# A change to a kernel

A Trainium2 kernel in raw Bass. Each change is traced through the code before it is run; then its result is given, and at the end why.

## The inputs

From the reference program:

~~~python
D_MODEL = 1024
BATCH = 1
SEQ = 256
DEPTH = 1
GRID_W = 64
CTX_LEN = 256
EPS = 1e-6
N_MOD = 6
SGU_WIDTH = 1024
SGU_CHUNK = 128
SGU_GROUPS = 8
SGU_GROUP_DIM = SGU_WIDTH // SGU_GROUPS
GLA_HEADS = 4
GLA_KEY_DIM = D_MODEL // 2
GLA_VAL_DIM = D_MODEL
GLA_HEAD_K = GLA_KEY_DIM // GLA_HEADS
GLA_HEAD_V = GLA_VAL_DIM // GLA_HEADS
GLA_RANK = 16
GLA_GATE_NORMALIZER = 16.0
GLA_CHUNK = 64
D_FF = 2816
CONV_K = 3
IN_SPLITS = (SGU_WIDTH, SGU_WIDTH, GLA_KEY_DIM, GLA_VAL_DIM, D_MODEL, D_MODEL, GLA_KEY_DIM, GLA_VAL_DIM, 2 * GLA_RANK)
D_IN = sum(IN_SPLITS)
OFF_KVG = sum(IN_SPLITS[:6])
DEPTH_2 = 2
N_MIXERS = 2
N_META = 16
GDN_HEADS = 8
GDN_HEAD_DIM = 128
GDN_WIDTH = GDN_HEADS * GDN_HEAD_DIM
GDN_CONV = 4
CHUNK = 64
META_PAD = (-N_META) % CHUNK
SC_WIDTH = D_MODEL
SC_CONV = 3
FFN_CONV = 3
N_LAYERS_A = (DEPTH_2 + 1) // 2
N_LAYERS_B = DEPTH_2 // 2
ALPHA = (2.0 * DEPTH_2) ** 0.25
BETA_INIT = (8.0 * DEPTH_2) ** -0.25
LN_EPS = 1e-5
RMS_EPS = 1e-6
L2_EPS = 1e-6
def setup_inputs(seed=0):
    out = dict(first_inputs(seed))
    for name, value in second_inputs(seed + 1).items():
        if name != "x":
            out[name + "_2"] = value
    return out
def setup_inputs(seed=0):
    import zlib
    import numpy as np
    out = dict(_drawn_inputs(seed))
    spreads = {}
    factors = {'c_ctx': 3.712,
     'b_ada': 4.296,
     'sgu_ln_g': 7.745,
     'sgu_ln_b': 64.0,
     'sgu_b': 3.903,
     'gla_b2': 8.0,
     'gla_norm_g': 4.202,
     'ffn_conv_b': 8.0,
     'a_norm_2': 22.965}
    for name, (base, spread) in spreads.items():
        noise = np.random.default_rng([zlib.crc32(name.encode()), seed]).standard_normal(out[name].shape)
        drawn = base * np.exp(spread * noise) if base else spread * noise
        out[name] = __import__('jax').numpy.asarray(drawn.astype(out[name].dtype))
    for name, factor in factors.items():
        out[name] = (out[name] * factor).astype(out[name].dtype)
    return out
~~~

## The kernel

This version passes the check below. Parts that the changes do not touch are left out, as marked.

~~~python
from contextlib import ExitStack
import numpy as np
import concourse.bass as bass
from concourse import mybir
F32 = mybir.dt.float32
F32R = mybir.dt.float32r
I32 = mybir.dt.int32
ALU = mybir.AluOpType
ACT = mybir.ActivationFunctionType
ds = bass.ds
P = 128
D = 1024
KD = D // P
N1 = 256
META = 16
N2 = META + N1
FF = 2816
KF = FF // P
HG, DK, DV = 4, 128, 256
RANK = 16
GC = 64
GRID = 64
HN = 8
# ... lines 24 to 26 left out
CHUNKS = [(0, 128), (128, 128), (256, 16)]
# ... lines 28 to 54 left out
def bass_two_blocks(nc, a, out):
    ctx = ExitStack()
    with ctx:
        base = nc.sbuf_base + (-nc.sbuf_base) % 64
        where = [base]
        def at(name, shape, offset, dt=F32):
            return nc.alloc_sbuf_tensor_at(name, shape, dt, offset=offset)
# ... lines 62 to 74 left out
        ident = sb("ident", [P, P])
        averages = sb("averages", [P, 4, P])
        over_d, over_dv, over_dh, ones = (averages[:, i] for i in range(4))
# ... lines 78 to 100 left out
        sq = sb("sq", [P, KD, N2])
        arena = where[0]
# ... lines 103 to 163 left out
        qkv = at("qkv", [P, 24, N2], arena)
        ksq = at("ksq", [P, HN, N2], arena + 26112)
        qg = at("qg", [P, HN, N2], arena + 34816)
        sz = at("sz", [P, HN, N2], arena + 43520)
        osq2 = at("osq2", [P, HN, N2], arena)
        convc = at("convc", [P, 4, N2], arena + 43520)
        on = at("on", [P, HN, N2], arena + 52224)
        conva = at("conva", [P, 4, N2], arena + 52224)
        s2 = at("s2", [P, HN, P], arena + 60928)
        sel = at("sel", [HN, HN, P], arena + 65024)
        tok = at("tok", [HN, 10, N2], arena + 69120)
# ... lines 175 to 180 stand in the diff
        pick = at("pick", [P, HN, HN], arena + 82240)
        cb = []
        for c, (_, cn) in enumerate(CHUNKS):
            B = {}
            if c < 2:
# ... lines 186 to 203 left out
        banks = [ctx.enter_context(nc.psum_tensor(f"bank{i}", [P, 512], F32)) for i in range(8)]
# ... lines 205 to 207 left out
        hi_ready, lo_ready, unit_used, banks_free = sems("hi_ready lo_ready unit_used banks_free")
# ... lines 209 to 231 left out
        conv4_seq, conv4_done, conv4_act = sems("conv4_seq conv4_done conv4_act")
        ba_done, tok_act, gcum_ready, tok_ready, tokx_done, toks_ready = sems(
            "ba_done tok_act gcum_ready tok_ready tokx_done toks_ready")
        qsq_ready, qss_done, qstd_ready, bc_done, bc_used = sems("qsq_ready qss_done qstd_ready bc_done bc_used")
# ... lines 236 to 241 left out
        onorm_sq, onorm_done, onorm_ms, onorm_std, onorm_r, ob2_done, on_used, sz_ready = sems(
            "onorm_sq onorm_done onorm_ms onorm_std onorm_r ob2_done on_used sz_ready")
        out_ready, stored = sems("out_ready stored")
        RMS_CTX, RMS_X, RMS_F, RMS_END, LN0 = 0, 1, 2, 3, 4
        S_X, S_GU, S_O, S_MERGED, S_F, S_H, S_ON, S_LN0, S_LN1, S_U, S_LN2 = range(11)
        whole = (a_hi, a_lo)
        half0 = (a_hi[:, :, 0:N1], a_lo[:, :, 0:N1])
# ... lines 249 to 254 stand in the diff
        G_ROWS, K_TOK, K_K, K_Q, V_TOK = range(5)
        def stage_banks(c, stage):
            b = 4 + 2 * ((5 * c + stage) % 2)
            return (b, b + 1)
        INV = [(0, (1, 2)), (3, (4, 5)), (6, (7,))]
# ... lines 260 to 270 left out
        def _(sp):
# ... lines 272 to 278 left out
            small(ident[:], a["ident"], first_in)
# ... lines 280 to 380 left out
        def _(pool):
# ... lines 382 to 384 left out
            pool.sem_inc(banks_free, SLOTS)
# ... lines 386 to 404 left out
            pool.wait_ge(pre_used, K_K + 1)
            pool.tensor_tensor(uu, mt, levels[:, 0].unsqueeze(1).broadcast_to([P, HN, P]), ALU.mult).then_inc(uu_pool, 1)
            pool.wait_ge(uu_pool, 1)
            pool.tensor_tensor(uu, ident[:].unsqueeze(1).broadcast_to([P, HN, P]), uu, ALU.subtract).then_inc(uu_pool, 1)
# ... lines 409 to 419 left out
        def _(pe):
            mm = nc.tensor.matmul
            def three(dst, pairs):
                n = 0
                last = 3 * len(pairs) - 1
# ... lines 425 to 441 left out
            def lin(name, n, ops, split=None, to=None, its=None, tiles=None):
                u0, t0 = UNIT0[name], TILE0[name]
                if to:
                    gather_first(to)
                def tile(it, s):
                    pe.wait_ge(lo_ready, it * 4 + (u0 + s + 1))
                    pe.wait_ge(banks_free, it * 4 + (t0 + s + 1))
                    m = 0
                    for k in range(KD):
                        if s == 0 and split is not None:
                            pe.wait_ge(split_ready, 8 * split + k + 1)
                        for w_, x_ in ((w_hi, ops[0]), (w_hi, ops[1]), (w_lo, ops[0])):
                            ins = mm(banks[s][:, 0:n], w_[:, s, k], x_[:, k, 0:n], start=(m == 0), stop=(m == 3 * KD - 1))
                            m += 1
                    ins.then_inc(unit_used, 1)
                    if to and s >= 2:
                        for i in ((0, 1), (2,))[s - 2]:
                            gather(to, it * 4 + i)
                if tiles:
                    for t in range(*tiles):
                        tile(t // SLOTS, t % SLOTS)
                    return
                with pe.Fori(*(its or (0, TILES_OF[name] // 4))) as it:
                    for s in range(SLOTS):
                        tile(it, s)
            def lin_tokens(name, tiles, pair=None):
                u0, t0 = UNIT0[name], TILE0[name]
                def two(it, s):
                    pe.wait_ge(lo_ready, it * 4 + (u0 + s + 2))
                    pe.wait_ge(banks_free, it * 4 + (t0 + s + 2))
                    for t in range(tiles):
                        dst = banks[s + t * 2 // tiles][:, 256 * (t % (tiles // 2)):][:, 0:256] \
                            .rearrange("p (u m) -> p u m", u=2)
                        tk = slice(t * P, t * P + P)
# ... lines 476 to 488 left out
            def down(i, n, to):
# ... lines 490 to 492 left out
                with pe.Fori(0, 2) as it:
                    for j in range(4):
                        pe.wait_ge(banks_free, it * 4 + (t0 + j + 1))
# ... lines 496 to 561 left out
            def scores(d):
# ... lines 563 to 569 left out
                for blk in range(2):
                    e, l = GC * d, GC * (1 - d)
                    tk = slice(blk * P, (blk + 1) * P)
# ... lines 573 to 590 left out
            def states(d):
                pe.wait_ge(kt_ready, 4 * d + 4)
                pe.wait_ge(banks_free, out_of("w_v"))
# ... lines 594 to 603 left out
            def outputs():
# ... lines 605 to 607 left out
                for blk in range(2):
                    for hh in range(HG):
                        for half in range(2):
                            c0, col = ((hh % 2) * 2 + half) * P, hh * DV + half * P
# ... lines 612 to 649 left out
            for b in range(2):
                pe.wait_ge(osq_ready, b + 1)
                for hh in (2 * b, 2 * b + 1):
                    for half in range(2):
                        ins = mm(banks[4 + b][:, (hh % 2) * N1:(hh % 2 + 1) * N1], over_dv, osq[:, hh, half],
# ... lines 655 to 665 left out
            lin("a_in", N2, whole, S_H, its=(0, 6))
            pe.wait_ge(gdn_in, 96)
            for j in range(2):
                for k in range(KD):
                    ins = mm(banks[6 + j][0:HN, 0:N2], wba[:, k, j * HN:(j + 1) * HN], h[:, k],
                             start=(k == 0), stop=(k == KD - 1))
                ins.then_inc(ba_done, 1)
            def head_rows(bank, src, n0, n1, done):
                for hh in range(HN):
                    ins = mm(banks[bank][0:HN, n0:n1], pick[:, hh], src[:, hh, n0:n1], start=(hh == 0), stop=(hh == HN - 1))
# ... lines 676 to 703 stand in the diff
                            pe.wait_ge(vb_ready, last_c + 1)
                        else:
                            pe.wait_ge(pre_used, 4 * last_c + last + 1)
                    for heads, dst in octet(stage_banks(c, stage), P if stage in (K_TOK, V_TOK) else cn, cn):
                        for i in range(4):
                            hh = heads.start + i
                            if stage == G_ROWS:
                                ins = mm(dst[:, i], sel[:, hh, 0:cn], tok[:, 1, tk], start=True, stop=True)
                            elif stage in (K_TOK, V_TOK):
                                ins = nc.tensor.transpose(dst[:, i], qkv[:, (8 if stage == K_TOK else 16) + hh, tk], ident[:])
                            else:
# ... lines 715 to 725 stand in the diff
                    for i in range(heads.stop - heads.start):
                        ins = nc.tensor.transpose(dst[:, i], cb[c][src][0:cn, heads.start + i], ident[0:cn, 0:cn])
                ins.then_inc(dst_sem, 1)
            def wait_flip(n):
                pe.wait_ge(u_ready_act, n + 1)
# ... lines 731 to 737 left out
            for lv in range(1, LOG2P):
                now = [c for c in range(3) if (lv, c) in STEP]
                before = {c: STEP[lv - 1, c] if lv > 1 else None for c in now}
                for c in now:
                    cn, B, i = CHUNKS[c][1], cb[c], STEP[lv, c]
# ... lines 743 to 747 left out
                    for heads, dst in octet((INV[c][0],), cn // 2, cn):
                        for hh in range(HN):
                            ins = mm(dst[:, hh].rearrange("p (n b) -> p n b", b=2 ** lv), B[f"ml{lv % 2}"][0:cn, hh],
                                     firsts(B["tt"][0:cn], lv)[:, hh], start=True, stop=True)
                    ins.then_inc(y_done, 1)
                for c in now:
                    cn, B, i = CHUNKS[c][1], cb[c], STEP[lv, c]
# ... lines 755 to 757 left out
                    for heads, dst in octet((INV[c][0],), cn // 2, cn):
                        for hh in range(HN):
                            ins = mm(dst[:, hh], B["uu"][0:cn, hh], B["yy"][0:cn, hh], start=True, stop=True)
# ... lines 761 to 765 left out
            def w_t(c):
                cn, B = CHUNKS[c][1], cb[c]
                if c == 2:
                    pe.wait_ge(wt_ready, 1)
                for heads, dst in octet((4, 5), cn, P):
                    for i in range(4):
                        hh = heads.start + i
                        ins = mm(dst[:, i], B["kbeg"][0:cn, hh], B["uu"][0:cn, hh], start=True, stop=True)
                ins.then_inc(wt_done, 1)
            for c, (c0, cn) in enumerate(CHUNKS):
                B, tk = cb[c], slice(c0, c0 + cn)
# ... lines 777 to 782 stand in the diff
                        hh = heads.start + i
                        ins = mm(dst[:, i], B["uu"][0:cn, hh], B["vb"][0:cn, hh], start=True, stop=(c == 0))
                        if c:
                            ins = mm(dst[:, i], B["tt"][:, hh], s2[:, hh], start=False, stop=True)
                ins.then_inc(vn_done, 1)
                if c < 2:
# ... lines 789 to 795 stand in the diff
                    pe.wait_ge(ov_taken, c)
                if c < 2:
                    for heads, dst in octet((6, 7), P, P):
                        for i in range(4):
                            hh = heads.start + i
                            ins = mm(dst[:, i], B["kdc"][0:cn, hh], vnew[0:cn, hh], start=True, stop=True)
                for heads, dst in octet((2, 3), cn, P):
                    for i in range(4):
                        hh = heads.start + i
                        ins = mm(dst[:, i], vnew[0:cn, hh], B["qkd"][0:cn, hh], start=True, stop=(c == 0))
                        if c:
                            ins = mm(dst[:, i], s2[:, hh], qg[:, hh, tk], start=False, stop=True)
                ins.then_inc(ov_done, 1)
            pe.wait_ge(onorm_sq, 3)
            head_rows(5, osq2, N1, N2, onorm_done)
            pe.wait_ge(onorm_r, 1)
            for i in range(4):
                if i >= 2:
                    pe.wait_ge(on_used, i - 1)
                for j in range(2):
                    ins = mm(banks[6 + i % 2][:, j * N1:(j + 1) * N1], sel[:, 2 * i + j], tok[:, 5, 0:N1], start=True, stop=True)
# ... lines 817 to 825 stand in the diff
            down(1, N2, mean("down1"))
            ln_norm(LN0 + 1)
            lin("b_cx", N2, whole, S_LN1)
            lin("b_b", N2, whole)
            lin("b_out", N2, (u_hi, u_lo), S_U, mean("b_out"))
            ln_norm(LN0 + 2)
            lin("up2", N2, whole, S_LN2)
# ... lines 833 to 835 left out
        def _(act):
            act_n = [0]
            def link(ins):
                act_n[0] += 1
                ins.then_inc(act_seq, 1)
                act.wait_ge(act_seq, act_n[0])
            def fn(out_, in_, f, **kw):
                return nc.scalar.activation(out_, in_, f, **kw)
            def round_unit(u, s):
                act.wait_ge(landed[s], u * 4 + 16 - 4 * s)
                fn(w_hi[:, s], w_raw[:, s], ACT.Copy).then_inc(hi_ready, 1)
            def lin(name, evac, its=None, after=None):
                u0 = UNIT0[name]
                with act.Fori(*(its or (0, TILES_OF[name] // 4))) as it:
                    for s in range(SLOTS):
                        act.wait_ge(unit_used, it * 4 + (u0 + s + 1))
                        if evac is not None:
                            evac(it * 4 + s, s)
                        round_unit(it * 4 + (u0 + s + 4), s)
                        if after is not None:
                            after(it * 4 + s)
# ... lines 857 to 885 left out
            def square_after(name):
                def after(t):
                    act.wait_ge(banks_free, t + (TILE0[name] + 5))
                    fn(sq[:, ds(t, 1), 0:N1], x[:, ds(t, 1)], ACT.Square).then_inc(sq_ready, 1)
                return after
            def root(i, n, e):
                act.wait_ge(ms_ready, i + 1)
                c0, bank = (N1, 4) if i == RMS_CTX else (0, 5)
                fn(rstd[:, c0:c0 + n], banks[bank][:, 0:n], ACT.Sqrt, bias=eps6[:, e:e + 1]).then_inc(std_ready, 1)
# ... lines 895 to 899 left out
            for k in range(KD):
                fn(sq[:, k, 0:N1], ctxt[:, k], ACT.Square).then_inc(sq_ready, 1)
# ... lines 902 to 906 left out
            def mod_rows(j):
# ... lines 908 to 910 left out
                fn(modrow[:, j % 2], banks[6 + j % 2][0:2, :], ACT.Copy).then_inc(modrow_ready, 1)
# ... lines 912 to 932 left out
            fn(wlr_hi[:], wlr[:], ACT.Copy).then_inc(wlr_ready, 1)
            lin("w_k", lambda t, s: fn(k1[:, ds(t, 1)], banks[s][:, :].unsqueeze(1), ACT.Copy).then_inc(banks_free, 1))
            def units(name, evac, a_, b_):
                u0 = UNIT0[name]
                for u in range(a_, b_):
                    act.wait_ge(unit_used, u0 + u + 1)
                    evac(u, u % SLOTS)
                    round_unit(u0 + u + 4, u % SLOTS)
            act.wait_ge(lr_done, 1)
            fn(lrs[:], banks[6][0:96, :], ACT.Copy).then_inc(lr_hi, 1)
            act.wait_ge(w2_in, 96)
            fn(w2s[:], w2[:], ACT.Copy).then_inc(w2_ready, 1)
            act.wait_ge(c_in, 16)
            fn(csil[:], csil[:], ACT.Silu).then_inc(csil_ready, 1)
            lin("w_q", lambda t, s: fn(q1[:, ds(t, 1)], banks[s][:, 0:N1].unsqueeze(1), ACT.Copy, scale=DK ** -0.5)
                .then_inc(banks_free, 1))
# ... lines 949 to 952 left out
            def evac_v(t, s):
                if s % 2 == 0:
                    return
                for b, dst in ((s - 1, vx), (s, vc)):
                    fn(dst[:, :, (t - 1) * P:(t + 1) * P], banks[b][:, :].rearrange("p (t m) -> p t m", t=2), ACT.Copy) \
                        .then_inc(banks_free, 1)
            def evac_vs(t, s):
                if s % 2 == 0:
                    return
                for b in range(2):
                    fn(vs[:, b, (t - 1) * P:(t + 1) * P], banks[s - 1 + b][:, 0:2 * P], ACT.Gelu).then_inc(banks_free, 1)
            def evac_u(t, s):
                fn(gu[:, t], banks[s][:, 0:N1], ACT.Gelu).then_inc(banks_free, 1)
            def evac_r(t, s):
                fn(sr[:, t], banks[s][:, 0:N1], ACT.Silu).then_inc(banks_free, 1)
            def powers(d):
# ... lines 969 to 971 left out
                last = flat[:, :, :, GC - 1] if d == 0 else flat[:, :, :, 0]
                fn(dec[:, d], last, ACT.Exp, scale=1 / 16).then_inc(exps_ready, 1)
# ... lines 974 to 976 left out
            def keys(d, blks):
                for blk in blks:
# ... lines 979 to 981 left out
                    fn(spare_hi[:, 2 * blk:2 * blk + 2], banks[4 + blk % 2][:, :].rearrange("p (h k) -> p h k", h=2),
                       ACT.Copy).then_inc(kt_ready, 1)
# ... lines 984 to 1030 left out
            lin("w_ga", lambda t, s: fn(ga[:, ds(t, 1)], banks[s][:, 0:N1].unsqueeze(1), ACT.Sigmoid).then_inc(banks_free, 1))
            lin("w_gb", lambda t, s: fn(gb[:, ds(t, 1)], banks[s][:, 0:N1].unsqueeze(1), ACT.Sigmoid).then_inc(banks_free, 1))
            split(S_O, half0[0], o1[:].rearrange("p h v t -> p (h v) t"), ob_ready, 0)
            lin("w_br_a", None)
            def round_merged(t):
                act.wait_ge(merged, t + 1)
                fn(half1[0][:, ds(t, 1)], gb[:, ds(t, 1)], ACT.Copy).then_inc(split_hi, 1)
# ... lines 1038 to 1041 left out
            def ffn(i, n, f, w_center, bias):
# ... lines 1043 to 1048 left out
                def tiles(it, first):
                    for p in range(2):
# ... lines 1051 to 1059 left out
                        fn(cbuf[:, p, 0:n], banks[s][:, 0:n], ACT.Identity, **kw).then_inc(banks_free, 1)
# ... lines 1061 to 1064 left out
                        fn(vbuf[:, p, 0:n], banks[s + 1][:, 0:n], ACT.Copy).then_inc(banks_free, 1)
# ... lines 1066 to 1079 left out
            def qkv_tiles(it, first):
                for s in range(SLOTS):
                    act.wait_ge(unit_used, it * 4 + (u0 + s + 1))
                    if not first:
                        act.wait_ge(conv4_act, it * 4 + (s - 3))
                    fn(conva[:, s], banks[s][:, 0:N2], ACT.Copy)
                    fn(convc[:, s], banks[s][:, 0:N2], ACT.Copy, scale=pv[:, ds(it * 4 + (PV["a_conv"] + 3 * 24 + s), 1)]) \
                        .then_inc(banks_free, 1)
                    round_unit(it * 4 + (u0 + s + 4), s)
            def qkv_activate(it):
                for s in range(SLOTS):
                    act.wait_ge(conv4_done, it * 4 + (s + 1))
                    fn(qkv[:, ds(it * 4 + s, 1)], convc[:, s].unsqueeze(1), ACT.Silu).then_inc(conv4_act, 1)
# ... lines 1093 to 1097 left out
            fn(ksq[:], qkv[:, 8:16], ACT.Square).then_inc(qsq_ready, 1)
            qkv_activate(5)
            fn(sq[:], qkv[:, 0:8], ACT.Square).then_inc(qsq_ready, 1)
            act.wait_ge(gdn_in, 96)
            act.wait_ge(ba_done, 2)
            fn(tok[:, 0], banks[6][0:HN, 0:N2], ACT.Sigmoid).then_inc(tok_act, 1)
            fn(tok[:, 1], banks[7][0:HN, 0:N2], ACT.Identity, bias=hb[:, 1:2]).then_inc(tok_act, 1)
            fn(hb[:, 2:3], hb[:, 0:1], ACT.Exp).then_inc(tok_act, 1)
            act.wait_ge(tok_act, 2)
            link(fn(tok[:, 5], tok[:, 1], ACT.Abs))
            link(fn(tok[:, 5], tok[:, 5], ACT.Exp, scale=-1.0))
            fn(tok[:, 5], tok[:, 5], ACT.Ln, bias=1.0).then_inc(tok_act, 1)
            def evac_z(t, s):
                fn(sz[:, t - 24], banks[s][:, 0:N2], ACT.Copy).then_inc(banks_free, 1)
            def length(j):
                act.wait_ge(qss_done, j + 1)
                fn(tok[:, 7 - j], banks[4 + j][0:HN, 0:N2], ACT.Sqrt, bias=eps6[0:HN, 0:1]).then_inc(qstd_ready, 1)
            act.wait_ge(conv4_act, 24)
            length(0)
            units("a_in", evac_z, 24, 25)
            act.wait_ge(gcum_ready, 1)
# ... lines 1119 to 1132 stand in the diff
                act.wait_ge(pre_used, 4 * c + G_ROWS + 1)
                fn(cb[c]["dd"][0:cn], cb[c]["dd"][0:cn], ACT.Exp).then_inc(dcy_exp, 1)
            def values(c):
                cn = CHUNKS[c][1]
                act.wait_ge(pre_done, 5 * c + V_TOK + 1)
                for heads, src in octet(stage_banks(c, V_TOK), P, cn):
                    for i in range(4):
# ... lines 1140 to 1148 stand in the diff
                values(c)
            act.wait_ge(banks_free, out_of("a_in"))
            fn(sz[:], sz[:], ACT.Silu).then_inc(sz_ready, 1)
            def flipped(c, dst, n):
                cn = CHUNKS[c][1]
                act.wait_ge(ut_done, n + 1)
                heads, src = octet(INV[c][1], cn, cn)[0]
                fn(cb[c][dst][0:cn, heads], src, ACT.Copy).then_inc(u_ready_act, 1)
            for c in range(3):
                flipped(c, "tt", c)
            for lv in range(1, LOG2P):
                now = [c for c in range(3) if (lv, c) in STEP]
                for c in now:
                    cn = CHUNKS[c][1]
                    act.wait_ge(y_done, STEP[lv, c] + 1)
                    _, src = octet((INV[c][0],), cn // 2, cn)[0]
                    fn(cb[c]["yy"][0:cn], src, ACT.Copy).then_inc(y_ready, 1)
                for c in now:
                    flipped(c, "uu", 3 + STEP[lv, c])
            def norm_root(j, tk):
                act.wait_ge(onorm_ms, j + 1)
                fn(tok[:, 5, tk], tok[:, 5, tk], ACT.Sqrt, bias=eps6[0:HN, 0:1], scale=1 / P).then_inc(onorm_std, 1)
            nc.scalar.preload_act_table(ACT.Sqrt)
            for c, (c0, cn) in enumerate(CHUNKS):
                act.wait_ge(vn_done, c + 1)
                heads, src = octet((0, 1), P, cn)[0]
                fn(vnews[c][0:cn, heads], src, ACT.Copy).then_inc(vnew_act, 1)
# ... lines 1176 to 1188 left out
                fn(osq2[:, :, c0:c0 + cn], on[:, :, c0:c0 + cn], ACT.Square).then_inc(onorm_sq, 1)
            norm_root(1, slice(N1, N2))
            act.wait_ge(on_used, 5)
            for k in range(KD):
                fn(a_hi[:, k, 0:N2], on[:, k], ACT.Copy).then_inc(split_hi, 1)
            lin("a_out", None)
            def ln(i):
                for k in range(KD):
                    act.wait_ge(cent_ready, 8 * (i - LN0) + k + 1)
                    fn(sq[:, k], h[:, k], ACT.Square).then_inc(sq_ready, 1)
# ... lines 1199 to 1206 left out
            with act.Fori(0, 4) as it:
                for s in range(SLOTS):
                    act.wait_ge(unit_used, it * 4 + (u0 + s + 1))
                    act.wait_ge(p_used, it * 2 + (s // 2 + 1))
                    fn((abuf if s % 2 == 0 else vbuf)[:, s // 2], banks[s][:, 0:N2], ACT.Copy).then_inc(banks_free, 1)
                    round_unit(it * 4 + (u0 + s + 4), s)
            def round_u(t):
                act.wait_ge(banks_free, t + (TILE0["b_b"] + 5))
                fn(u_hi[:, ds(t, 1)], ucv[:, ds(t, 1)], ACT.Copy).then_inc(split_hi, 1)
# ... lines 1216 to 1224 left out
        def _(dve):
            v = nc.vector
            dve_n = [0]
            def link(ins):
                dve_n[0] += 1
                ins.then_inc(dve_seq, 1)
                dve.wait_ge(dve_seq, dve_n[0])
# ... lines 1232 to 1285 left out
            mid, last = slice(2 * RANK, 4 * RANK), slice(4 * RANK, 6 * RANK)
# ... lines 1287 to 1289 left out
            v.tensor_tensor(w2s[last], w2[last], w2s[last].bitcast(F32), ALU.subtract).then_inc(w2_split, 1)
# ... lines 1291 to 1316 left out
            def differences(d):
                flat = ebuf[:, d].rearrange("p h (c t) -> p (h c) t", t=GC)
                last = (flat[:, :, GC - 1:GC] if d == 0 else flat[:, :, 0:1]).broadcast_to([P, HG * 8, GC])
# ... lines 1320 to 1367 left out
            def layer_norm_stats():
                dve.wait_ge(banks_free, out_of("w_vs"))
# ... lines 1370 to 1378 left out
            dve.wait_ge(banks_free, out_of("w_v"))
# ... lines 1380 to 1403 left out
            dve.wait_ge(banks_free, out_of("w_u"))
# ... lines 1405 to 1420 left out
            dve.wait_ge(banks_free, out_of("w_r"))
# ... lines 1422 to 1436 left out
            def lin(name, take):
                u0 = UNIT0[name]
                with dve.Fori(0, TILES_OF[name] // 4) as it:
                    for s in range(SLOTS):
                        dve.wait_ge(unit_used, it * 4 + (u0 + s + 1))
                        take(it * 4 + s, s)
# ... lines 1443 to 1450 left out
            lin("w_br_a", lambda t, s: v.tensor_tensor(ga[:, ds(t, 1)], banks[s][:, 0:N1].unsqueeze(1), ga[:, ds(t, 1)],
                                                       ALU.mult).then_inc(banks_free, 1))
            def merge(t, s):
                v.tensor_tensor(gb[:, ds(t, 1)], banks[s][:, 0:N1].unsqueeze(1), gb[:, ds(t, 1)], ALU.mult) \
                    .then_inc(banks_free, 1)
                dve.wait_ge(banks_free, t + (TILE0["w_br_b"] + 5))
# ... lines 1457 to 1459 left out
            def residual(name, j, dst, gains):
                def take(t, s):
                    v.scalar_tensor_tensor(x[:, ds(t, 1)], banks[s][:, 0:N1].unsqueeze(1), mod[:, 0, ds(t + j * KD, 1)],
                                           x[:, ds(t, 1)], ALU.mult, ALU.add).then_inc(banks_free, 1)
                    dve.wait_ge(banks_free, t + (TILE0[name] + 5))
# ... lines 1465 to 1470 left out
            def ffn(i, n, taps):
                t0, j0, nt = TILE0[f"up{i}"], KF * i, len(taps)
                c0 = conv_links[0]
                conv_links[0] += KF * (nt - 1)
                with dve.Fori(0, KF // 2) as it:
                    for m, (w, to, frm) in enumerate(taps):
                        for p in range(2):
                            if m == 0:
                                dve.wait_ge(banks_free, it * 4 + (t0 + 2 * p + 5))
                            else:
                                dve.wait_ge(conv_seq, it * (2 * (nt - 1)) + (c0 + 2 * (m - 1) + p + 1))
# ... lines 1482 to 1513 left out
            t0 = TILE0["a_in"]
            with dve.Fori(0, 6) as it:
                for m in range(3):
                    for s in range(SLOTS):
                        if m == 0:
                            dve.wait_ge(banks_free, it * 4 + (t0 + s + 5))
                        else:
                            dve.wait_ge(conv4_seq, it * 8 + (4 * (m - 1) + s + 1))
                        dst = convc[:, s, 3 - m:N2]
                        v.scalar_tensor_tensor(dst, conva[:, s, 0:N2 - 3 + m],
                                               pv[:, ds(it * 4 + (PV["a_conv"] + 24 * m + s), 1)], dst, ALU.mult, ALU.add) \
                            .then_inc(conv4_done if m == 2 else conv4_seq, 1)
            link(v.memset(tokm[:], 1.0))
            for c0, _ in CHUNKS:
                ins = v.memset(tokm[:, c0:c0 + 1], 0.0)
            link(ins)
            dve.wait_ge(tok_act, 4)
            link(v.scalar_tensor_tensor(tok[:, 5], tok[:, 1], 0.0, tok[:, 5], ALU.max, ALU.add))
            link(v.tensor_scalar(tok[:, 5], tok[:, 5], hb[:, 2:3], -1.0, ALU.mult, ALU.mult))
            link(v.tensor_tensor_scan(tok[:, 1], tokm[:], tok[:, 5], 0.0, ALU.mult, ALU.add))
            for ci, (c0, cn) in enumerate(CHUNKS):
                ins = v.tensor_copy(glast[:, ci:ci + 1], tok[:, 1, c0 + cn - 1:c0 + cn])
            link(ins)
            for ci, (c0, cn) in enumerate(CHUNKS):
                ins = v.tensor_scalar(tok[:, 3, c0:c0 + cn], tok[:, 1, c0:c0 + cn], glast[:, ci:ci + 1], -1.0,
                                      ALU.subtract, ALU.mult)
            ins.then_inc(gcum_ready, 1)
            dve.wait_ge(tok_act, 7)
            dve.wait_ge(qstd_ready, 1)
# ... lines 1543 to 1554 stand in the diff
                dd = B["dd"][0:cn]
                def staged(stage, width):
                    dve.wait_ge(pre_done, 5 * c + stage + 1)
                    return octet(stage_banks(c, stage), width, cn)
                def each_head(stage):
                    return [(h0.start + i, src[:, i]) for h0, src in staged(stage, cn) for i in range(4)]
                def per_token(j, hh):
                    return toks[0:cn, c, j, hh:hh + 1]
                def per_tokens(j, heads, n_):
                    return toks[0:cn, c, j, heads].unsqueeze(2).broadcast_to([cn, heads.stop - heads.start, n_])
                for hh, src in each_head(G_ROWS):
# ... lines 1566 to 1581 stand in the diff
                dve.wait_ge(pre_used, 4 * c + K_K + 1)
                v.tensor_tensor(uu, mt, levels[0:cn, 0, 0:cn].unsqueeze(1).broadcast_to([cn, HN, cn]), ALU.mult) \
                    .then_inc(uu_dve, 1)
                dve.wait_ge(uu_dve, 2 * c - 1)
                v.tensor_tensor(uu, ident[0:cn, 0:cn].unsqueeze(1).broadcast_to([cn, HN, cn]), uu, ALU.subtract) \
                    .then_inc(uu_dve, 1)
            dve.wait_ge(qstd_ready, 2)
            link(v.reciprocal(tok[:, 6], tok[:, 6]))
            link(v.tensor_scalar(tok[:, 6], tok[:, 6], 128 ** -0.5, None, ALU.mult))
            link(v.tensor_tensor(tok[:, 9], tok[:, 6], tok[:, 6], ALU.mult))
            def flipped(c, dst, n_):
                if c == 2:
                    return
                cn = CHUNKS[c][1]
# ... lines 1596 to 1600 left out
            for lv in range(1, LOG2P):
                now = [c for c in range(3) if (lv, c) in STEP]
                for c in now:
                    cn = CHUNKS[c][1]
# ... lines 1605 to 1611 left out
            def gated_outputs(chunks, tk):
                dve.wait_ge(onorm_sq, chunks)
                dve.wait_ge(sz_ready, 1)
                link(v.scalar_tensor_tensor(on[:, :, tk], on[:, :, tk], col("a_norm", 0), sz[:, :, tk], ALU.mult, ALU.mult))
            for c, (_, cn) in enumerate(CHUNKS):
# ... lines 1617 to 1625 left out
                else:
                    decay = glb[:, :, c:c + 1].broadcast_to([P, HN, P])
                    link(v.tensor_tensor(s2[:], s2[:], decay, ALU.mult))
                    for heads, src in octet((6, 7), P, P):
                        ins = v.tensor_tensor(s2[:, heads], s2[:, heads], src, ALU.add)
                ins.then_inc(s2_ready, 1)
# ... lines 1632 to 1642 stand in the diff
            for i in range(4):
                dve.wait_ge(ob2_done, i + 1)
                two = on[:, 2 * i:2 * i + 2, 0:N1]
                v.tensor_tensor(two, two, banks[6 + i % 2][:, :].rearrange("p (h t) -> p h t", h=2), ALU.mult) \
                    .then_inc(on_used, 1)
            dve.wait_ge(ob2_done, 5)
# ... lines 1649 to 1652 left out
            def add_to_h(t, s):
                v.scalar_tensor_tensor(h[:, ds(t, 1)], h[:, ds(t, 1)], ALPHA, banks[s][:, 0:N2].unsqueeze(1), ALU.mult,
                                       ALU.add).then_inc(banks_free, 1)
# ... lines 1656 to 1679 left out
            with dve.Fori(0, 4) as it:
                for p in range(2):
                    dve.wait_ge(banks_free, it * 4 + (t0 + 2 * p + 6))
# ... lines 1683 to 1697 left out
            def gate(t, s):
                v.tensor_tensor(ucv[:, ds(t, 1)], banks[s][:, 0:N2].unsqueeze(1), ucv[:, ds(t, 1)], ALU.mult) \
                    .then_inc(banks_free, 1)
# ... lines 1701 to 1717 left out
def _layout(i):
# ... lines 1719 to 1722 left out
    tiles = {"w_u": 8, "w_vs": 8, "w_q": 4, "w_r": 8, "w_ga": 8, "w_gb": 8, "w_k": 4, "w_v": 8}
# ... lines 1724 to 1728 left out
    a_in = f(i["a_w_in_2"])[0]
# ... lines 1730 to 1787 left out
~~~

## The check

Each version is built for the chip and then run in the instruction-level simulator with its race detector on. The run must end, and the outputs must be finite and agree with the reference within bounds. A version can fail by a data race, a semaphore race, a deadlock, NaN or inf, wrong values, a read of memory that it has not written, or a refusal by the build. The simulator fills memory that was never written with NaN and refuses most reads of bytes that still belong to an earlier tile.

## Change 1, to the kernel above

~~~diff
--- before.py
+++ after.py
@@ -175,6 +175,8 @@
         tokm = at("tokm", [HN, N2], arena + 80000)
         toks = at("toks", [P, 3, 5, HN], arena + 81088)
         glast = at("glast", [HN, 4], arena + 81568)
+        glsp = at("glsp", [HN, HN, 4], arena + 82496)
+        tok5sp = at("tok5sp", [HN, HN, N2 - N1], arena + 82624)
         glb = at("glb", [P, HN, 3], arena + 81600)
         hb = at("hb", [HN, 4], arena + 81696)
         wba = at("wba", [P, KD, 2 * HN], arena + 81728)
@@ -249,6 +251,7 @@
         half1 = (a_hi[:, :, N1:], a_lo[:, :, N1:])
         def out_of(name):
             return TILE0[name] + TILES_OF[name] + 4
+        CHUNK_ENDS = [(c0, c0 + cn) for c0, cn in CHUNKS]
         STEPS = [(lv, c) for lv in range(1, LOG2P) for c, (_, cn) in enumerate(CHUNKS) if 2 ** lv < cn]
         STEP = {step: i for i, step in enumerate(STEPS)}
         FLIPS = list(range(len(CHUNKS))) + [c for _, c in STEPS]
@@ -676,28 +679,27 @@
                 ins.then_inc(done, 1)
             pe.wait_ge(qsq_ready, 1)
             head_rows(4, ksq, 0, N2, qss_done)
-            lin("a_in", N2, whole, tiles=(24, 28))
+            lin("a_in", N2, whole, tiles=(24, 27))
+            pe.wait_ge(qsq_ready, 2)
+            head_rows(5, sq, 0, N2, qss_done)
+            lin("a_in", N2, whole, tiles=(27, 29))
             pe.wait_ge(tok_ready, 1)
             for ci, (c0, cn) in enumerate(CHUNKS):
                 for j, r in enumerate((7, 1, 2, 3, 8)):
                     ins = nc.tensor.transpose(banks[6][0:cn, (5 * ci + j) * HN:(5 * ci + j + 1) * HN],
                                               tok[:, r, c0:c0 + cn], ident[0:HN, 0:HN])
             ins.then_inc(tokx_done, 1)
-            for hh in range(HN):
-                ins = mm(banks[7][:, 3 * hh:3 * hh + 3], sel[:, hh], glast[:, 0:3], start=True, stop=True)
-            ins.then_inc(tokx_done, 1)
-            pe.wait_ge(qsq_ready, 2)
-            head_rows(5, sq, 0, N2, qss_done)
-            for hh in range(HN):
-                if hh < 4:
-                    pe.wait_ge(*((qstd_ready, 1), (qstd_ready, 2), (toks_ready, 1), (toks_ready, 2))[hh])
-                else:
-                    pe.wait_ge(bc_used, hh - 3)
-                mm(banks[4 + hh % 4][:, 0:N2], sel[:, hh], tok[:, 2], start=True, stop=True).then_inc(bc_done, 1)
-            pe.wait_ge(bc_used, HN)
+            mm(banks[7][:, 0:4 * HN], ones[0:HN], glsp[:].rearrange("p h c -> p (h c)"), start=True, stop=True) \
+                .then_inc(tokx_done, 1)
+            pe.wait_ge(qstd_ready, 2)
             for c, (c0, cn) in enumerate(CHUNKS):
                 tk = slice(c0, c0 + cn)
                 for stage in range(5):
+                    if c == 0 and stage in (G_ROWS, K_K, K_Q):
+                        t = 29 + (G_ROWS, K_K, K_Q).index(stage)
+                        lin("a_in", N2, whole, tiles=(t, t + 1))
+                    if c == 0 and stage == K_TOK:
+                        pe.wait_ge(toks_ready, 2)
                     if 5 * c + stage >= 2:
                         last_c, last = divmod(5 * c + stage - 2, 5)
                         if last == V_TOK:
@@ -715,11 +717,16 @@
                                 ins = mm(dst[:, i], qkv[:, 8 + hh, tk], qkv[:, (8 if stage == K_K else 0) + hh, tk],
                                          start=True, stop=True)
                     ins.then_inc(pre_done, 1)
-                    if c == 0 and stage < 4:
-                        lin("a_in", N2, whole, tiles=(28 + stage, 29 + stage))
+                    if c == 1 and stage < 4:
+                        for hh in (2 * stage, 2 * stage + 1):
+                            if hh == 0:
+                                pe.wait_ge(banks_free, out_of("a_in"))
+                            elif hh >= 4:
+                                pe.wait_ge(bc_used, hh - 3)
+                            mm(banks[hh % 4][:, 0:N2], sel[:, hh], tok[:, 2], start=True, stop=True).then_inc(bc_done, 1)
             pe.wait_ge(pre_used, 12)
             pe.wait_ge(vb_ready, 3)
-            pe.wait_ge(banks_free, out_of("a_in"))
+            pe.wait_ge(bc_used, HN)
             def flip(c, src, dst_sem):
                 cn = CHUNKS[c][1]
                 for heads, dst in octet(INV[c][1], cn, cn):
@@ -777,6 +784,9 @@
                 vnew = vnews[c]
                 if c:
                     pe.wait_ge(wt_ready, c)
+                    if c == 2:
+                        pe.wait_ge(onorm_sq, 1)
+                        head_rows(4, osq2, *CHUNK_ENDS[0], onorm_done)
                     pe.wait_ge(s2_ready, c)
                 for heads, dst in octet((0, 1), P, cn):
                     for i in range(4):
@@ -789,7 +799,7 @@
                     w_t(c + 1)
                 if c == 2:
                     pe.wait_ge(onorm_sq, 2)
-                    head_rows(4, osq2, 0, N1, onorm_done)
+                    head_rows(4, osq2, *CHUNK_ENDS[1], onorm_done)
                 pe.wait_ge(vnew_act, c + 1)
                 pe.wait_ge(vnew_dve, c + 1)
                 if c:
@@ -817,9 +827,8 @@
                 ins.then_inc(ob2_done, 1)
             pe.wait_ge(onorm_r, 2)
             pe.wait_ge(ov_taken, 3)
-            for hh in range(HN):
-                ins = mm(banks[3][:, 16 * hh:16 * hh + 16], sel[:, hh], tok[:, 5, N1:N2], start=True, stop=True)
-            ins.then_inc(ob2_done, 1)
+            mm(banks[3][:, 0:HN * (N2 - N1)], ones[0:HN], tok5sp[:].rearrange("p h t -> p (h t)"), start=True, stop=True) \
+                .then_inc(ob2_done, 1)
             lin("a_out", N2, whole, S_ON, mean("a_out"))
             ln_norm(LN0)
             lin("up1", N2, whole, S_LN0)
@@ -1119,14 +1128,15 @@
             fn(tok[:, 2], tok[:, 1], ACT.Exp).then_inc(tok_act, 1)
             fn(tok[:, 3], tok[:, 3], ACT.Exp).then_inc(tok_act, 1)
             fn(glast[:, 0:3], glast[:, 0:3], ACT.Exp).then_inc(tok_act, 1)
-            units("a_in", evac_z, 25, 28)
+            units("a_in", evac_z, 25, 27)
+            length(1)
+            units("a_in", evac_z, 27, 29)
             act.wait_ge(tokx_done, 2)
             for ci, (c0, cn) in enumerate(CHUNKS):
                 ins = fn(toks[0:cn, ci], banks[6][0:cn, ci * 5 * HN:(ci + 1) * 5 * HN]
                          .rearrange("p (j h) -> p j h", j=5), ACT.Copy)
             ins.then_inc(toks_ready, 1)
-            fn(glb[:], banks[7][:, 0:3 * HN].rearrange("p (h c) -> p h c", h=HN), ACT.Copy).then_inc(toks_ready, 1)
-            length(1)
+            fn(glb[:], banks[7][:, 0:4 * HN].rearrange("p (h c) -> p h c", h=HN)[:, :, 0:3], ACT.Copy).then_inc(toks_ready, 1)
             nc.scalar.preload_act_table(ACT.Exp)
             def decays(c):
                 cn = CHUNKS[c][1]
@@ -1140,9 +1150,9 @@
                         hh = heads.start + i
                         ins = fn(cb[c]["vb"][0:cn, hh], src[:, i], ACT.Identity, scale=toks[0:cn, c, 0, hh:hh + 1])
                 ins.then_inc(vb_ready, 1)
-            units("a_in", evac_z, 28, 29)
+            units("a_in", evac_z, 29, 30)
             decays(0)
-            units("a_in", evac_z, 29, 32)
+            units("a_in", evac_z, 30, 32)
             for c in range(3):
                 if c:
                     decays(c)
@@ -1543,12 +1553,14 @@
             link(v.reciprocal(tok[:, 8], tok[:, 7]))
             link(v.tensor_tensor(tok[:, 8], tok[:, 8], tok[:, 8], ALU.mult))
             link(v.tensor_tensor(tok[:, 8], tok[:, 8], tok[:, 0], ALU.mult))
+            v.tensor_tensor(glsp[:], glast[:].unsqueeze(1).broadcast_to([HN, HN, 4]),
+                            ident[0:HN, 0:HN].unsqueeze(2).broadcast_to([HN, HN, 4]), ALU.mult)
             v.tensor_tensor(tok[:, 3], tok[:, 3], tok[:, 8], ALU.mult).then_inc(tok_ready, 1)
-            for hh in range(HN):
-                dve.wait_ge(bc_done, hh + 1)
-                if hh == 0:
-                    dve.wait_ge(conv4_act, 24)
-                v.tensor_tensor(qg[:, hh], qkv[:, hh], banks[4 + hh % 4][:, 0:N2], ALU.mult).then_inc(bc_used, 1)
+            dve.wait_ge(conv4_act, 24)
+            def gated_queries(h0):
+                for hh in (h0, h0 + 1):
+                    dve.wait_ge(bc_done, hh + 1)
+                    v.tensor_tensor(qg[:, hh], qkv[:, hh], banks[hh % 4][:, 0:N2], ALU.mult).then_inc(bc_used, 1)
             dve.wait_ge(toks_ready, 2)
             for c, (_, cn) in enumerate(CHUNKS):
                 B = cb[c]
@@ -1566,16 +1578,22 @@
                     ins = v.scalar_tensor_tensor(dd[:, hh], src, per_token(1, hh), levels[0:cn, LOG2P, 0:cn],
                                                  ALU.subtract, ALU.add)
                 ins.then_inc(pre_used, 1)
+                if c == 1:
+                    gated_queries(0)
                 for heads, src in staged(K_TOK, P):
                     if c < 2:
                         v.tensor_tensor(B["kdc"][0:cn, heads], src, per_tokens(3, heads, P), ALU.mult)
                     ins = v.tensor_tensor(B["kbeg"][0:cn, heads], src, per_tokens(2, heads, P), ALU.mult)
                 ins.then_inc(pre_used, 1)
+                if c == 1:
+                    gated_queries(2)
                 dve.wait_ge(dcy_exp, c + 1)
                 for stage, dst in ((K_K, "mt"), (K_Q, "qkd")):
                     for hh, src in each_head(stage):
                         ins = v.scalar_tensor_tensor(B[dst][0:cn, hh], src, per_token(4, hh), dd[:, hh], ALU.mult, ALU.mult)
                     ins.then_inc(pre_used, 1)
+                    if c == 1:
+                        gated_queries(4 if stage == K_K else 6)
             for c in (1, 2):
                 cn = CHUNKS[c][1]
                 uu, mt = cb[c]["uu"][0:cn], cb[c]["mt"][0:cn]
@@ -1632,11 +1650,16 @@
                 if c == 1:
                     gated_outputs(2, slice(0, N1))
             def factor(j, tk):
-                dve.wait_ge(onorm_done, j + 1)
+                dve.wait_ge(onorm_done, j + 2)
                 v.tensor_tensor(tok[:, 5, tk], banks[4 + j][0:HN, tk], tok[:, 9, tk], ALU.mult).then_inc(onorm_ms, 1)
                 dve.wait_ge(onorm_std, j + 1)
                 link(v.reciprocal(tok[:, 5, tk], tok[:, 5, tk]))
-                v.tensor_tensor(tok[:, 5, tk], tok[:, 5, tk], tok[:, 6, tk], ALU.mult).then_inc(onorm_r, 1)
+                last = v.tensor_tensor(tok[:, 5, tk], tok[:, 5, tk], tok[:, 6, tk], ALU.mult)
+                if j:
+                    link(last)
+                    last = v.tensor_tensor(tok5sp[:], tok[:, 5, tk].unsqueeze(1).broadcast_to([HN, HN, N2 - N1]),
+                                           ident[0:HN, 0:HN].unsqueeze(2).broadcast_to([HN, HN, N2 - N1]), ALU.mult)
+                last.then_inc(onorm_r, 1)
             factor(0, slice(0, N1))
             factor(1, slice(N1, N2))
             gated_outputs(3, slice(N1, N2))
~~~

### Trace

1. Diff, in order.
   - Allocation: `glsp` (128 bytes) and `tok5sp` (512 bytes) at arena+82496 and +82624. `CHUNK_ENDS` is added.
   - PE: a_in tiles regrouped. `head_rows(5, sq…)` moves earlier. One `ones` matmul into bank 7 replaces eight `sel` ones. The bc matmuls move into chunk 1 and to banks 0..3.
   - PE recurrence: the chunk 0 and chunk 1 norm sums are separate, in bank 4. One `ones` matmul goes into bank 3.
   - ACT: `units` regrouped, `length(1)` earlier, glb copy sliced from 32 columns.
   - DVE: `glsp` product, `gated_queries`, `factor` waits j+2, `tok5sp` product.

2. Addresses. `wba` is 81728+512=82240. `pick` is 8·8·4=256 bytes, 82240 to 82496. `glsp` covers 82496..82624 and `tok5sp` 82624..83136. `glast` 81568..81584, `glb` 81600..81696 and `hb` 81696..81712 are clear of them. The `cb` offsets are in left-out lines, so an overlap there cannot be settled; among the printed tensors there is none.

3. Who writes `glast`? DVE copies columns 0, 1, 2 and ACT exponentiates `glast[:, 0:3]`. The new product reads `glast[:]`, so column 3 (arena+81580..81584) is read with no printed write under that name. Does it reach a result? glsp[k,h,c]=glast[k,c]·ident[k,h], and the matmul column 4h+c sums only rhs column 4h+c. Column 3 feeds only columns 4h+3, which `[:, :, 0:3]` drops. What remains is whether those bytes hold never-written NaN. The arena is reused from the first block, whose tensors are in left-out lines: k1, q1, vx, vc, sr, ga, gb, ebuf and others are sizeable. Stale finite bytes are plausible, but not proven. This stays as a risk.

4. Is the product right? ones[0:8] is [8,128] and glsp is [8,32]; output [128,32] holds glast[h,c] at 4h+c on every partition, given that `ones` holds 1.0. K=8 on both operands, fp32, 32 columns. glb takes [P,8,3]. DVE waits `tok_act` 7 (counts: sigmoid 1, identity 2, hb 3, Ln 4, tok2 5, tok3 6, glast 7), so the exponentials have landed. glsp has no increment; the following DVE instruction carries `tok_ready`. The Trainium skill's page on PSUM calls the VectorE queue strict FIFO, and the DVE page says the next op does not start until the pipe empties, so the later increment covers it.

5. PE tile run. Tiles 24,25,26, then `qsq_ready` 2, head sums, 27,28, later 29 (G_ROWS), 30 (K_K), 31 (K_Q): eight tiles, each once. ACT units: 24 | 25,26 | length(1) | 27,28 | 29 | 30,31: same set. Unit 28 is rounded after tile 24, 29 after 25, 30 after 26, 31 after 27. Each precedes its PE tile without needing a later PE step.

6. Deadlock around `length(1)`? ACT needs `qss_done` 2, which PE gives after tile 26 and `qsq_ready` 2. ACT issued that increment before `ba_done` and `length(0)`. ACT then evacuates 27,28, waits `tokx_done` 2; PE waits `tok_ready`, which needs tok_act 7 and qstd_ready 1, both earlier. PE then waits `qstd_ready` 2, already issued. ACT unit 29 waits for PE tile 29, which PE issues before chunk 0 G_ROWS. `decays(0)` needs pre_used 1 from DVE, which needs toks_ready 2 and pre_done 1. No cycle.

7. Banks 4..7 in the pre stage. Chunk 0 stage 0 uses 4+2·0 = banks 4,5: bank 4 was read by length(0), bank 5 by length(1), closed by `qstd_ready` 2. Stage 1 uses 6,7: read by the toks and glb copies, closed by the new `toks_ready` 2 wait. Tile 30 and 31 use banks 2 and 3 with their own `banks_free` wait.

8. bc matmuls. Chunk 1 stage 0: hh 0 waits `banks_free` out_of("a_in"), all 32 evacuations, which ACT issues before `values(0)`. hh 0,1 go to banks 0,1. Stage 1: hh 2,3 to banks 2,3. Stage 2: hh 4 waits bc_used 1, hh 5 waits 2. Stage 3: hh 6 waits 3, hh 7 waits 4. Each reused bank's reader is exactly the one waited for.

9. DVE side of it: G_ROWS then queries 0,1 (bc_done 1,2, issued before PE's stage 1); K_TOK then 2,3; K_K then 4,5; K_Q then 6,7. PE stage 2 waits pre_used 5, stage 3 waits 6, V_TOK waits 7; all these increments precede the queries that follow them. At stage 2, bc_used 1 and 2 come from queries(0), which need only stage 0 work. dcy_exp 2 comes from decays(1), after values(0), which needs pre_done 5; PE passed that. No cycle.

10. Data of the moved bc step: `tok[:, 2]` has no later printed writer, q rows are covered by `conv4_act` 24, and `qg` is read by PE only after `bc_used` 8. `osq2` aliases the q rows but is written in the recurrence, after PE's bc_used 8. Inversion banks 0 and 3 and (1,2) are freed by the same wait.

11. Recurrence, c=2. wt_ready 2 shows w_t(2) evacuated from banks 4,5. `onorm_sq` 1 then comes from ACT's iteration 0, whose square covers that iteration's own `c0`. That needs ov_done 1, given long before PE reaches c=2. Lines 1176 to 1188 are left out, but the square is printed at loop depth. Chunk 0 fills bank 4 columns 0..128 and chunk 1 columns 128..256. The Trainium skill's page on PSUM says a first matmul clears bits of the whole bank, not data, so chunk 0's finished sums survive.

12. Norm counts: onorm_done reaches 1, 2, then 3 for bank 5. factor(0) waits 2, factor(1) waits 3. For j=1 the multiply is linked, then tok5sp is formed and carries onorm_r 2. The matmul gives tok5[h,t] at 16h+t in bank 3, 128 columns, the former layout, after `ov_taken` 3.

13. Weighing: orders, banks and values close. The riskiest new access is the read of `glast` column 3, kept from results by the `[:, :, 0:3]` slice. Its bytes and the hidden `cb` offsets are the open points. The forecast is a pass, with never-written memory, or NaN from it, as the main alternative.

Verdict before the run: it passes the check (chance of passing: 69 in 100).

### Result

The version read memory that it had not written, or went out of bounds.

~~~text
RuntimeError: Attempt to read data for sbuf tensor glast_150 (id: 107) accessed memory that's potentially conflicting with
  - adaw21_94 (line 61, 
~~~

## Trying a fix

Step 3 found it: `glast[:]` takes in column 3, arena+81580..81584, which no printed line writes under `glast`. The message, cut after line 61, names `adaw21_94` as conflicting. The product, its tile, matmul and copy should keep three columns, leaving nothing unwritten.

~~~diff
--- before.py
+++ after.py
@@ -176,5 +176,5 @@
         toks = at("toks", [P, 3, 5, HN], arena + 81088)
         glast = at("glast", [HN, 4], arena + 81568)
-        glsp = at("glsp", [HN, HN, 4], arena + 82496)
+        glsp = at("glsp", [HN, HN, 3], arena + 82496)
         tok5sp = at("tok5sp", [HN, HN, N2 - N1], arena + 82624)
         glb = at("glb", [P, HN, 3], arena + 81600)
@@ -690,5 +690,5 @@
                                               tok[:, r, c0:c0 + cn], ident[0:HN, 0:HN])
             ins.then_inc(tokx_done, 1)
-            mm(banks[7][:, 0:4 * HN], ones[0:HN], glsp[:].rearrange("p h c -> p (h c)"), start=True, stop=True) \
+            mm(banks[7][:, 0:3 * HN], ones[0:HN], glsp[:].rearrange("p h c -> p (h c)"), start=True, stop=True) \
                 .then_inc(tokx_done, 1)
             pe.wait_ge(qstd_ready, 2)
@@ -1137,5 +1137,5 @@
                          .rearrange("p (j h) -> p j h", j=5), ACT.Copy)
             ins.then_inc(toks_ready, 1)
-            fn(glb[:], banks[7][:, 0:4 * HN].rearrange("p (h c) -> p h c", h=HN)[:, :, 0:3], ACT.Copy).then_inc(toks_ready, 1)
+            fn(glb[:], banks[7][:, 0:3 * HN].rearrange("p (h c) -> p h c", h=HN), ACT.Copy).then_inc(toks_ready, 1)
             nc.scalar.preload_act_table(ACT.Exp)
             def decays(c):
@@ -1554,6 +1554,6 @@
             link(v.tensor_tensor(tok[:, 8], tok[:, 8], tok[:, 8], ALU.mult))
             link(v.tensor_tensor(tok[:, 8], tok[:, 8], tok[:, 0], ALU.mult))
-            v.tensor_tensor(glsp[:], glast[:].unsqueeze(1).broadcast_to([HN, HN, 4]),
-                            ident[0:HN, 0:HN].unsqueeze(2).broadcast_to([HN, HN, 4]), ALU.mult)
+            v.tensor_tensor(glsp[:], glast[:, 0:3].unsqueeze(1).broadcast_to([HN, HN, 3]),
+                            ident[0:HN, 0:HN].unsqueeze(2).broadcast_to([HN, HN, 3]), ALU.mult)
             v.tensor_tensor(tok[:, 3], tok[:, 3], tok[:, 8], ALU.mult).then_inc(tok_ready, 1)
             dve.wait_ge(conv4_act, 24)
~~~

The product now reads only the three columns that DVE and ACT write, and fills all 24 columns of `glsp`. The matmul and the copy use the same 24, so `glb` keeps its layout. The tile shrinks to 96 bytes and no semaphore count changes. The remaining risk lies in what the first fault hid: the new tiles' placement against the left-out `cb` offsets, and the moved bank uses later on. A pass is likelier than not. Chance of passing: 77 in 100.

The patched version passed the check.

The run confirms that the narrowed read is accepted and that no further fault stops the check; the patched version was not run on a chip. The patch cures the fault, since nothing reads column 3 any more. It gives up no overlap and no part of the change: the single `ones` matmul stays, now 24 columns wide. Its four hunks were tested only together.

## Why change 1 failed

The deciding rule comes from the check: most reads of bytes that still belong to an earlier tile are refused, this one included, whatever becomes of the result. Before the change the PE code read only `glast[:, 0:3]`, so the fourth column was never touched.

The code indicates that only the checker objects. Stale column 3 reaches only columns 4h+3 of the bank 7 product, and `[:, :, 0:3]` drops them, whatever they hold. No chip run was made.

The trace in hindsight. Step 3 went wrong after finding the right bytes: it asked whether they reach a result and said "Stale finite bytes are plausible". It assumed that old finite data would be accepted. For this read the check refuses both memory never written and memory of an earlier tile, so neither state of the bytes could pass. Step 13 called this read the riskiest access and left its bytes open, yet still forecast a pass, with the slice as the defence. The slice protects values, not the read itself.

Step 4 also leaned on the pipe emptying between Vector instructions. The Trainium skill's VectorE page warns that this drain is not a data-visibility fence. The unincremented `glsp` product before `tok_ready` rests instead on the strict FIFO order of the queue, which step 4 also names; the patched version keeps that form and passed the check.

To carry over. When a change widens a read from a slice such as `glast[:, 0:3]` to the whole tensor, list the writers of every added column. Under this check, discarding the result later does not excuse the read, and most reads of bytes that still belong to an earlier tile are refused, like reads of unwritten ones.
